# A change to a kernel

A Trainium2 kernel in Tile. Each change is traced through the code before it is run; then its result is given, and at the end why.

## The inputs

From the reference program:

~~~python
D_MODEL = 2048
BATCH = 1
SEQ = 256
DEPTH = 1
MLA_HEADS = 16
MLA_Q_RANK = 512
MLA_KV_RANK = 512
MLA_NOPE = 128
MLA_ROPE = 64
MLA_V = 128
MLA_QK_DIM = MLA_NOPE + MLA_ROPE
ROPE_THETA = 10000.0
FOX_HEADS = 16
FOX_HEAD_DIM = 128
FOX_FORGET_BIAS = 2.0
MLA_WIDTH = MLA_HEADS * MLA_V
FOX_WIDTH = FOX_HEADS * FOX_HEAD_DIM
MIX_WIDTH = MLA_WIDTH + FOX_WIDTH
Q_BLOCK = 128
PEER_HEADS = 8
PEER_QUERY_DIM = 256
PEER_HALF = PEER_QUERY_DIM // 2
PEER_N_KEYS = 128
PEER_N_EXPERTS = PEER_N_KEYS * PEER_N_KEYS
PEER_TOPK = 16
PEER_BLOCK = 128
NORM_EPS = 1e-6
IN_SPLIT_SIZES = (MLA_Q_RANK, MLA_KV_RANK, MLA_ROPE,
                  FOX_WIDTH, FOX_WIDTH, FOX_WIDTH, FOX_HEADS,
                  MLA_WIDTH, FOX_WIDTH)
IN_WIDTH = sum(IN_SPLIT_SIZES)
IN_SPLIT_POINTS = tuple(sum(IN_SPLIT_SIZES[:i + 1]) for i in range(len(IN_SPLIT_SIZES) - 1))
DEPTH_2 = 2
CHUNK = 64
LEFT_CHUNKS = 8
BAND = (LEFT_CHUNKS + 1) * CHUNK
MAX_REL = 128
N_MEM = 256
MIX_WIDTH_2 = D_MODEL
def setup_inputs(seed=0):
    out = dict(first_inputs(seed))
    for name, value in second_inputs(seed + 1).items():
        if name != "x":
            out[name + "_2"] = value
    return out
def setup_inputs(seed=0):
    import zlib
    import numpy as np
    out = dict(_drawn_inputs(seed))
    spreads = {}
    factors = {'mix_norm_g': 3.499,
     'b_gate': 6.941,
     'mla_q_latent_g': 7.222,
     'mla_kv_latent_g': 6.316,
     'mla_q_norm_g': 7.723,
     'mla_k_norm_g': 7.638,
     'fox_q_norm_g': 5.064,
     'fox_k_norm_g': 5.705,
     'mem_2': 7.218,
     'a_rel_bias_2': 8.0,
     'b_gate_w_2': 3.529,
     'b_gate_b_2': 8.0,
     'b_norm_g_2': 8.0,
     'w_mem_kv_2': 6.137}
    for name, (base, spread) in spreads.items():
        noise = np.random.default_rng([zlib.crc32(name.encode()), seed]).standard_normal(out[name].shape)
        drawn = base * np.exp(spread * noise) if base else spread * noise
        out[name] = __import__('jax').numpy.asarray(drawn.astype(out[name].dtype))
    for name, factor in factors.items():
        out[name] = (out[name] * factor).astype(out[name].dtype)
    return out
~~~

## The kernel

This version passes the check below. Parts that the changes do not touch are left out, as marked.

~~~python
import numpy as np
import concourse.bacc as _bacc
import concourse.bass as bass
import concourse.tile as tile
from concourse import bass_utils, mybir
from concourse._compat import with_exitstack
F = mybir.dt.float32
R = mybir.dt.float32r
B16 = mybir.dt.bfloat16
I32 = mybir.dt.int32
U32 = mybir.dt.uint32
AF = mybir.ActivationFunctionType
OP = mybir.AluOpType
AX = mybir.AxisListType
P = 128
D = 2048
KT = 16
NEG = -1.0e30
EPS = 1e-6
# ... lines 20 to 22 left out
SLOTS = {"b64": 24, "b512": 6, "k1": 6, "k2": 9, "k4": 21, "k16": 1}
SIZES = {"b64": 64, "b512": 512, "k1": 1024, "k2": 2048, "k4": 4096, "k16": 16384}
# ... lines 25 to 28 left out
def tile_kernel(ctx, tc, a, o):
# ... lines 30 to 36 left out
    V, S, G, PE = nc.vector, nc.scalar, nc.gpsimd, nc.tensor
    uid = [0]
    def new(shape, dt=F, cls=None):
        n = 4 if dt != B16 else 2
        for s in shape[1:]:
            n *= s
        if cls is None:
            cls = next(c for c in SIZES if SIZES[c] >= n)
        uid[0] += 1
        return ar.tile(list(shape), dt, tag=cls, bufs=SLOTS[cls], name=f"{cls}_{uid[0]}")
    def const(shape, name, dt=F):
        return cp.tile(list(shape), dt, tag=name, name=name)
    def psum(tag, shape=(P, 512), dt=F):
        uid[0] += 1
# ... lines 51 to 58 stand in the diff
            self.gen, self.done = gen, False
        def step(self):
            if not self.done:
                try:
                    next(self.gen)
                except StopIteration:
                    self.done = True
        def finish(self):
            while not self.done:
                self.step()
    def spawn(gen):
        t = Task(gen)
        tasks.append(t)
        return t
# ... lines 73 to 77 left out
    def later(n, fn):
        def gen():
            for _ in range(n):
                yield
            fn()
        return spawn(gen())
# ... lines 84 to 86 left out
    pos = [0]
# ... lines 88 to 97 left out
    def split(i):
        if i < len(srcs):
            _, kt, n = srcs[i]
            r = raws.pop(i)
            hi = wp.tile([P, kt, n], R, tag="whi", bufs=SPLIT_BUFS, name=f"whi{i}")
            lo = wp.tile([P, kt, n], R, tag="wlo", bufs=SPLIT_BUFS, name=f"wlo{i}")
            for k in parts(i, kt):
                S.copy(hi[:, k], r[:, k])
                V.tensor_sub(lo[:, k], r[:, k], hi[:, k].bitcast(F))
            splits[i] = (hi, lo)
    def nxt():
        i = pos[0]
        pos[0] += 1
        split(i + AHEAD)
        load_raw(i + AHEAD + RAW_BUFS)
        return splits.pop(i)
# ... lines 114 to 125 left out
    def sel(x, k):
        return x[k // 4][:, k % 4] if isinstance(x, list) else x[:, k]
    def chunk(src_list, xs, after, before=None, n=512):
        def fn():
            if before:
                before()
            xh, xl = xs()
            acc = [psum("acc") for _ in range(2)]
            k0, np_ = 0, len(src_list)
            for pi in range(np_):
                kt = src_list[pi][1]
                hi, lo = nxt()
                for k in range(kt):
                    for tt in range(2):
                        tk = slice(tt * P, tt * P + P)
                        mm3(acc[tt][:, :n], sel(xh, k0 + k)[:, tk], sel(xl, k0 + k)[:, tk], hi[:, k], lo[:, k],
                            pi == 0 and k == 0, pi == np_ - 1 and k == kt - 1)
                k0 += kt
                if pi == np_ - 1:
                    after(acc)
                tick()
        job(src_list, fn)
    def pieces(ap, n=512):
        return [(ap[i], 4, n) for i in range(ap.shape[0])]
    ident = const([P, P], "ident")
    identb = const([P, P], "identb", B16)
    maskb = const([P, P], "maskb", B16)
    nhalf = const([P, 16], "nhalf")
    def rstd(ss, n, inv, eps, scale=None):
        r = new([P, n])
        G.tensor_scalar(r, ss, inv, eps, op0=OP.mult, op1=OP.add)
        G.tensor_tensor(r, r, nhalf[:, :n], op=OP.pow)
        return r
    def transposes(ins, evac):
        for b0 in range(0, len(ins), 2):
            nb = min(2, len(ins) - b0)
            pt = psum("bt", (P, 2, 256))
            for b in range(nb):
                for tt in range(2):
                    PE.transpose(pt[:, b, tt * P:(tt + 1) * P], ins[b0 + b][tt], ident)
            evac(b0, nb, pt[:, :nb])
    def evac_split(hi, lo, gain=None):
        def f(b0, nb, pt):
            if gain is None:
                S.copy(hi[:, b0:b0 + nb], pt)
                V.tensor_sub(lo[:, b0:b0 + nb], pt, hi[:, b0:b0 + nb].bitcast(F))
            else:
                for b in range(nb):
                    g = gain[:, b0 + b:b0 + b + 1]
                    S.activation(hi[:, b0 + b], pt[:, b], AF.Copy, scale=g)
# ... lines 176 to 178 left out
    def square_sums(dst, src, scale):
        junk = new([P, src.shape[2]], cls="b512" if src.shape[2] <= 128 else "k2")
        for j in range(src.shape[1]):
            S.activation(junk, src[:, j], AF.Square, scale=scale, accum_out=dst[:, j:j + 1])
    def heads4(ap):
        return ap.rearrange("p (h d) -> p h d", h=4)
    def bcast(r, n):
        return r.unsqueeze(2).to_broadcast([P, r.shape[1], n])
    def log_sigmoid(x, n, parts=P):
        t, u, w = (new([parts, n]) for _ in range(3))
        V.tensor_scalar(t, x, -1.0, None, op0=OP.mult)
        V.tensor_tensor(t, t, x, op=OP.min)
# ... lines 191 to 193 left out
        V.tensor_scalar(u, t, 1.0, None, op0=OP.add)
        V.tensor_scalar(w, u, -1.0, None, op0=OP.add)
# ... lines 196 to 202 left out
        V.tensor_scalar(x, x, 0.0, None, op0=OP.min)
        V.tensor_sub(x, x, t)
    def causal_heads(parts, extra, bias, vt, y):
        prob, probT, rs = {}, {}, {}
        def scores(h):
            pp = parts(h)
            sc = psum("bs", (P, 3, P))
            for q1 in range(2):
                out = sc[:, 1:3].rearrange("p a b -> p (a b)") if q1 else sc[:, 0]
                n = 256 if q1 else P
                for i, (qT, kT) in enumerate(pp):
                    PE.matmul(out, qT[:, q1 * P:(q1 + 1) * P], kT[:, :n], start=i == 0,
                              stop=extra is None and i == len(pp) - 1)
                if extra is not None:
                    extra(h, out, sc[:, 2 if q1 else 0], n)
            src = sc
            if bias is not None:
                src = new([P, 3, P], cls="k2")
                b = bias(h)
                V.tensor_tensor(src[:, 1:3], sc[:, 1:3], b, op=OP.add)
                V.tensor_tensor(src[:, 0], sc[:, 0], b[:, 1], op=OP.add)
            m = new([P, 4])
            pr = new([P, 3, P], cls="k2")
            V.tensor_reduce(m[:, 0:1], src[:, 0], axis=AX.X, op=OP.max, negate=True)
            V.tensor_reduce(m[:, 1:2], src[:, 1:3], axis=AX.XY, op=OP.max, negate=True)
            S.activation(pr[:, 0], src[:, 0], AF.Exp, bias=m[:, 0:1], accum_out=m[:, 2:3])
            S.activation(pr[:, 1:3], src[:, 1:3], AF.Exp, bias=m[:, 1:2], accum_out=m[:, 3:4])
# ... lines 230 to 232 left out
        def trans(h):
            pr = prob.pop(h)
            pt = psum("bt", (P, 3, P))
            for i in range(3):
                PE.transpose(pt[:, i], pr[:, i], ident)
            t = new([P, 3, P], cls="k2")
            V.tensor_copy(t, pt)
            probT[h] = t
        def values(h):
            t, r = probT.pop(h), rs.pop(h)
# ... lines 243 to 246 left out
            for tt in range(2):
                S.activation(y[:, tt, h], py[:, tt], AF.Copy, scale=r[:, tt:tt + 1])
        for s in range(6):
            if s >= 2:
                values(s - 2)
            if 1 <= s <= 4:
                trans(s - 1)
            if s < 4:
                scores(s)
            yield
# ... lines 257 to 262 stand in the diff
            xh, xl = new([P, 4, 256], R), new([P, 4, 256], R)
            for k in parts(i, 4):
                load(xr[:, k], a["xT"][:, 4 * i:4 * i + 4][:, k])
                if i == 0 and k.start == 0:
                    load(gm, a["g_mix"])
                    load_raw(0)
            if i:
                load_raw(i)
            for j in range(4):
                g = gm[:, 4 * i + j:4 * i + j + 1]
                S.activation(xh[:, j], xr[:, j], AF.Copy, scale=g)
                V.scalar_tensor_tensor(xl[:, j], xr[:, j], g, xh[:, j].bitcast(F), op0=OP.mult, op1=OP.subtract)
            st["x"][0].append(xh)
            st["x"][1].append(xl)
            if i < AHEAD:
# ... lines 278 to 335 stand in the diff
        rest = 2 * PI
        for bits in (7, 11, 15, None):
            c = rest if bits is None else np.floor(rest * 2.0 ** bits) / 2.0 ** bits
            rest -= c
            V.scalar_tensor_tensor(ang, k, -float(c), ang, op0=OP.mult, op1=OP.add)
        V.tensor_scalar(ang, ang, 3.1415925, -3.1415925, op0=OP.min, op1=OP.max)
        sn, cs = new([P, 2, 32]), new([P, 2, 32])
        yield
        S.activation(sn, ang, AF.Sin)
        S.activation(t, ang, AF.Sin, scale=0.5)
        yield
# ... lines 347 to 354 stand in the diff
                    V.scalar_tensor_tensor(tb[:, tt, i], g[:, half * 32:half * 32 + 32], scale, tr[:, tt],
                                           op0=OP.mult, op1=OP.mult)
            st["rope_" + nm] = tb
    def rope(dst, src, tb, tt, nh):
        def t(i):
            return tb[:, tt, i].unsqueeze(1).to_broadcast([P, nh, 32])
        x1, x2, o1, o2 = src[:, :, 0:32], src[:, :, 32:64], dst[:, :, 0:32], dst[:, :, 32:64]
        t1 = new([P, nh, 32])
        t2 = new([P, nh, 32])
        G.tensor_tensor(t1, x1, t(0), op=OP.mult)
        G.tensor_tensor(t2, x2, t(1), op=OP.mult)
        G.tensor_tensor(o1, t1, t2, op=OP.subtract)
        t1 = new([P, nh, 32])
        t2 = new([P, nh, 32])
# ... lines 369 to 406 stand in the diff
        ssk = const([P, 2], "kpe_ss")
        lf = new([P, 2, 16])
        bf = st["b_forget"]
        for tt in range(2):
            r = st["rx"][:, tt:tt + 1]
            V.tensor_scalar(kp[:, tt, 0], acc[tt][:, 0:64], r, None, op0=OP.mult)
            V.scalar_tensor_tensor(lf[:, tt], acc[tt][:, 64:80], r, bf, op0=OP.mult, op1=OP.add)
        cum = const([16, 256], "cum")
        st["kr"], st["ssk"], st["cum"] = kr, ssk, cum
        def gen():
            yield
            for tt in range(2):
                square_sums(ssk[:, tt:tt + 1], kp[:, tt], 1.0)
                rope(kr[:, tt], kp[:, tt], st["rope_k"], tt, 1)
            yield from log_sigmoid(lf.rearrange("p a b -> p (a b)"), 32)
            yield
            pc = psum("bs", (16, 2, P))
            PE.matmul(pc[:, 0], lf[:, 0], st["tri"], start=True, stop=True)
            PE.matmul(pc[:, 1], lf[:, 0], st["ones"], start=True, stop=False)
            PE.matmul(pc[:, 1], lf[:, 1], st["tri"], start=False, stop=True)
            S.activation(cum, pc.rearrange("p a b -> p (a b)"), AF.Copy, scale=-1.0)
        spawn(gen())
    yd = dp.tile([8, P, 2, 512], F, name="yd")
    def store_y(i, y):
        later(2, lambda: load(yd[i], y.rearrange("p a h d -> p a (h d)")))
    def norm_heads(acc, ss0, inv, key, gain, extra_scale=None, rope_src=None):
        outT = new([P, 4, 256])
        st[key] = outT
        ropeT = None
# ... lines 436 to 463 stand in the diff
                    S.copy(outT[:, b0:b0 + nb], pt)
                else:
                    S.activation(outT[:, b0:b0 + nb], pt, AF.Copy, scale=gain)
            transposes([[tok[:, tt, h] for tt in range(2)] for h in range(4)], ev)
            if rope_src is not None:
                yield
                transposes([[rt[:, tt, 2 * b:2 * b + 2].rearrange("p a b -> p (a b)") for tt in range(2)]
                            for b in range(2)], lambda b0, nb, pt: V.tensor_copy(ropeT[:, b0:b0 + nb], pt))
        return spawn(gen())
    att_queue = []
    def att_runner():
        while True:
# ... lines 476 to 478 left out
            for _ in att_queue.pop(0):
                yield
    def fox(g):
        def q_after(acc):
            st["fq_task"] = norm_heads(acc, None, 1.0 / P, ("fqT", g)[0] + str(g), st["gq_fox"], st["rx"])
        def k_after(acc):
            st["fk_task"] = norm_heads(acc, None, 1.0 / P, "fkT" + str(g), None, st["rx"])
        def v_after(acc):
            vt = new([P, 2, 4, P])
            for tt in range(2):
                S.activation(vt[:, tt].rearrange("p h d -> p (h d)"), acc[tt], AF.Copy, scale=st["rx"][:, tt:tt + 1])
            def gen():
                qT, kT = st.pop("fqT" + str(g)), st.pop("fkT" + str(g))
                for t in (st["fq_task"], st["fk_task"]):
                    while not t.done:
                        yield
                y = new([P, 2, 4, P])
                def extra(h, out, diag, n):
                    PE.matmul(out, ident[:16, 4 * g + h:4 * g + h + 1].to_broadcast([16, P]), st["cum"][:, :n], start=False, stop=False)
                    PE.matmul(diag, identb, maskb, start=False, stop=True)
                yield from causal_heads(lambda h: [(qT[:, h], kT[:, h])], extra, None, vt, y)
                store_y(4 + g, y)
# ... lines 501 to 505 left out
            return spawn(wait())
        return q_after, k_after, v_after
    def q_rope_after(j):
        def after(acc):
# ... lines 510 to 513 left out
            for tt in range(2):
                S.copy(raw[:, tt].rearrange("p h d -> p (h d)"), acc[tt])
            def gen():
                for tt in range(2):
                    t = new([P, 8, 64])
                    G.tensor_tensor(t, raw[:, tt], raw[:, tt], op=OP.mult)
                    V.tensor_reduce(sq[:, tt], t, axis=AX.X, op=OP.add)
                    rope(rot[:, tt], raw[:, tt], st["rope_q"], tt, 8)
                yield
            spawn(gen())
        return after
    def mla(g):
        def q_after(acc):
            j, h0 = g // 2, 4 * (g % 2)
            rot, sq = st["qrot", j], st["qss", j]
            st["mq", g] = norm_heads(acc, lambda tt: sq[:, tt, h0:h0 + 4], 1.0 / 192, "mqT%d" % g, st["gq_mla"],
                                     None, lambda tt: rot[:, tt, h0:h0 + 4])
        def k_after(acc):
            st["mk", g] = norm_heads(acc, lambda tt: st["ssk"][:, tt:tt + 1].to_broadcast([P, 4]), 1.0 / 192,
                                     "mkT%d" % g, None, None,
                                     lambda tt: st["kr"][:, tt].to_broadcast([P, 4, 64]))
        def v_after(acc):
            vt = new([P, 2, 4, P])
            for tt in range(2):
                S.copy(vt[:, tt].rearrange("p h d -> p (h d)"), acc[tt])
            qT, qr, kT, kr = (st.pop(n % g) for n in ("mqT%d", "mqT%d_r", "mkT%d", "mkT%d_r"))
            tq, tk = st["mq", g], st["mk", g]
            def gen():
                while not (tq.done and tk.done):
                    yield
                y = new([P, 2, 4, P])
                def parts(h):
                    pr = slice(64 * (h % 2), 64 * (h % 2) + 64)
                    return [(qT[:, h], kT[:, h]), (qr[pr, h // 2], kr[pr, h // 2])]
                def extra(h, out, diag, n):
                    PE.matmul(diag, identb, maskb, start=False, stop=True)
                yield from causal_heads(parts, extra, None, vt, y)
                store_y(g, y)
            st["att", g] = spawn(gen())
        return q_after, k_after, v_after
# ... lines 554 to 563 stand in the diff
    def mla_job(g, j):
        cq, ckv = lambda: st["cq"], lambda: st["ckv"]
        if j == 0:
            chunk(pieces(a["wq_up"][g // 2:g // 2 + 1]), cq, q_rope_after(g // 2))
        elif j == 1:
            chunk(pieces(a["wq_up"][2 + g:3 + g]), cq, mla(g)[0])
        else:
            w = a["wkv_up"]
            i = g if j == 2 else 4 + g
            chunk(pieces(w[i:i + 1]), ckv, mla(g)[j - 1])
    def gate(c):
        def before():
            bg = new([P, 512])
            load(bg, row(a["b_gate"], 512, off=512 * c))
# ... lines 578 to 580 left out
        def after(acc):
            bg, y = st.pop(("gin", c))
# ... lines 583 to 585 left out
            for tt in range(2):
                V.scalar_tensor_tensor(z[:, tt], acc[tt], st["rx"][:, tt:tt + 1], bg, op0=OP.mult, op1=OP.add)
            def gen():
                S.activation(z, z, AF.Sigmoid)
                G.tensor_tensor(z, z, y, op=OP.mult)
                yield
                yield
                transposes([[z[:, tt, b * P:(b + 1) * P] for tt in range(2)] for b in range(4)],
                           evac_split(hi, lo))
            st["mT_task", c] = spawn(gen())
        chunk(pieces(w1[13 + c]), xs, after, before=before)
    def wout(kg, first=False, last=False):
        for n in range(4):
            def fn(n=n):
                if first and n == 0:
                    xa = new([P, 2, D], cls="k16")
# ... lines 602 to 604 left out
                for j in range(2):
# ... lines 606 to 614 left out
                    if j == 1:
                        xa = st["xa"]
                        for tt in range(2):
                            xc = xa[:, tt, n * 512:(n + 1) * 512]
                            V.tensor_tensor(xc, acc[tt], xc, op=OP.add)
# ... lines 620 to 623 left out
    def x_ready(n):
        if n == 0:
            st["x_ss"] = new([P, 2, 4])
            st["h2"] = ([], [])
            gf = const([P, KT], "g_ffn")
# ... lines 629 to 633 left out
        def gen():
            yield
            junk = new([P, 512])
            for tt in range(2):
                S.activation(junk, xa[:, tt, n * 512:(n + 1) * 512], AF.Square, accum_out=st["x_ss"][:, tt, n:n + 1])
            transposes([[xa[:, tt, (4 * n + b) * P:(4 * n + b + 1) * P] for tt in range(2)] for b in range(4)],
                       evac_split(hi, lo, st["g_ffn"][:, 4 * n:4 * n + 4]))
            if n == 3:
                ss = new([P, 2])
                V.tensor_reduce(ss, st["x_ss"], axis=AX.X, op=OP.add)
                r = rstd(ss, 2, 1.0 / D, EPS)
                rh = const([P, 2], "rh")
                G.tensor_copy(rh, r)
                st["rh"] = rh
                load(xd, xa)
            yield
        st["xr", n] = spawn(gen())
# ... lines 651 to 653 left out
    for g in range(1, 4):
        for j in range(3):
            mla_job(*small.pop(0))
            fox_job(g, j)
    for c in range(4, 8):
        mla_job(*small.pop(0))
        gate(c)
    mla_job(*small.pop(0))
# ... lines 662 to 671 left out
    xd = dp.tile([P, 2, D], F, name="xd")
    slot = {}
    def peer_start():
# ... lines 675 to 677 left out
        io = const([P, P], "iota")
        load(io, row(a["c_iota"], P))
        st["sk"], st["iota"] = sk, io
        for nm in ("s", "i"):
            slot[nm] = new([P, 2, KT, 16], cls="k2")
        t = new([P, 3, 2, P])
        for i, nm in enumerate(("i1", "i2", "gt")):
            slot[nm] = t[:, i]
    def peer_q(c):
        def after(acc):
            tok = new([P, 2, 512])
            for tt in range(2):
                S.activation(tok[:, tt], acc[tt], AF.Copy, scale=st["rh"][:, tt:tt + 1])
            qT = new([P, 4, 256])
            def gen():
                yield
                transposes([[tok[:, tt, b * P:(b + 1) * P] for tt in range(2)] for b in range(4)],
                           lambda b0, nb, pt: S.copy(qT[:, b0:b0 + nb], pt))
                yield
                scs = []
                for tt in range(2):
                    p4 = psum("bs", (P, 4, P))
                    for b in range(4):
                        PE.matmul(p4[:, b], qT[:, b, tt * P:(tt + 1) * P], st["sk"][c // 2][:, 4 * (c % 2) + b],
                                  start=True, stop=True)
                    sc = new([P, 4, P])
                    S.copy(sc, p4)
                    scs.append(sc)
                yield
                for tt in range(2):
                    for b in range(4):
                        top16(slot["s"][:, tt, 4 * c + b], slot["i"][:, tt, 4 * c + b], scs[tt][:, b], P)
                        if b % 2:
                            yield
            st["pq", c] = spawn(gen())
        chunk(pieces(a["w_peer_q"][c]), lambda: st["h2"], after, before=peer_start if c == 0 else None)
    def top16(val, idx, src, n):
        iu = new([P, 16], U32)
        rest = new([P, n])
        V.max(val[:, 0:8], src)
        V.max_index(iu[:, 0:8], val[:, 0:8], src)
        V.match_replace(rest, val[:, 0:8], src, -3.0e38)
# ... lines 720 to 722 left out
    def route():
# ... lines 724 to 729 left out
        for tt in range(2):
            s, ix = slot["s"][:, tt], slot["i"][:, tt]
            ts, tp = new([P, 8, 16]), new([P, 8, 16])
            for h in range(8):
                cand = new([P, 16, 16])
                V.tensor_tensor(cand, s[:, 2 * h].unsqueeze(2).to_broadcast([P, 16, 16]),
                                s[:, 2 * h + 1].unsqueeze(1).to_broadcast([P, 16, 16]), op=OP.add)
# ... lines 737 to 739 left out
            V.tensor_scalar(hi, tp, 1.0 / 16, -0.46875, op0=OP.mult, op1=OP.add)
            V.tensor_scalar(hi, hi, 12582912.0, None, op0=OP.add)
            V.tensor_scalar(hi, hi, 12582912.0, None, op0=OP.subtract)
            V.scalar_tensor_tensor(lo, hi, -16.0, tp, op0=OP.mult, op1=OP.add)
            i16 = st["iota"][:, :16]
            for which, sel, nm in ((0, hi, "i1"), (1, lo, "i2")):
                for h0 in range(0, 8, 2):
                    eq = new([P, 2, 16, 16], cls="k2")
                    V.tensor_tensor(eq, sel[:, h0:h0 + 2].unsqueeze(3).to_broadcast([P, 2, 16, 16]),
                                    i16.unsqueeze(1).unsqueeze(1).to_broadcast([P, 2, 16, 16]), op=OP.is_equal)
                    src = ix.rearrange("p (h c) k -> p h c k", c=2)[:, h0:h0 + 2, which]
                    G.tensor_tensor(eq, eq, src.unsqueeze(2).to_broadcast([P, 2, 16, 16]), op=OP.mult)
                    V.tensor_reduce(slot[nm][:, tt, 16 * h0:16 * h0 + 32].rearrange("p (h k) -> p h k", h=2), eq,
                                    axis=AX.X, op=OP.add)
# ... lines 754 to 756 left out
            V.tensor_tensor(ts, ts, nm8.unsqueeze(2).to_broadcast([P, 8, 16]), op=OP.add)
            S.activation(ts, ts, AF.Exp)
            V.tensor_reduce(sm, ts, axis=AX.X, op=OP.add)
            V.reciprocal(sm, sm)
            V.tensor_tensor(slot["gt"][:, tt].rearrange("p (h k) -> p h k", h=8), ts,
                            sm.unsqueeze(2).to_broadcast([P, 8, 16]), op=OP.mult)
            yield
            pt = psum("bt", (P, 3, P))
            for i, nm in enumerate(("i1", "i2", "gt")):
                PE.transpose(pt[:, i], slot[nm][:, tt], ident)
# ... lines 767 to 769 left out
            S.copy(ghT[:, tk], pt[:, 2])
            V.tensor_sub(glT[:, tk], pt[:, 2], ghT[:, tk].bitcast(F))
            yield
            for tb in range(4 * tt, 4 * tt + 4):
                stage = new([P, P, 32])
                ohs = None
                for t0 in list(range(32 * tb, 32 * tb + 32, 4)) + [None]:
                    prev, ohs = ohs, None
                    if t0 is not None:
                        ohs = (t0, *(new([P, 4, P], R) for _ in range(3)))
                        io = st["iota"]
                        for j in range(4):
                            t = t0 + j
                            G.tensor_scalar(ohs[1][:, j], io, sT["i1"][:, t:t + 1], None, op0=OP.is_equal)
                            for dst, g in ((ohs[2], ghT.bitcast(F)), (ohs[3], glT)):
                                V.tensor_scalar(dst[:, j], io, sT["i2"][:, t:t + 1], g[:, t:t + 1],
                                                op0=OP.is_equal, op1=OP.mult)
                    if prev is not None:
# ... lines 788 to 793 left out
                        S.copy(stage[:, :, q:q + 4], pg.rearrange("p j i -> p i j"))
                    if t0 is not None:
# ... lines 796 to 798 left out
    def expert_u(c):
        def after(acc):
            tok = new([P, 2, 512])
            for tt in range(2):
                V.tensor_scalar(tok[:, tt], acc[tt], st["rh"][:, tt:tt + 1], None, op0=OP.mult)
            aT = new([P, 4, 256])
            def gen():
                yield
                transposes([[tok[:, tt, b * P:(b + 1) * P] for tt in range(2)] for b in range(4)],
                           lambda b0, nb, pt: S.activation(aT[:, b0:b0 + nb], pt, AF.Gelu))
                yield
                yield
                load(ad[c], aT.rearrange("p a b -> p (a b)"))
            st["u", c] = spawn(gen())
        def before():
# ... lines 814 to 819 left out
        chunk(pieces(a["peer_u"][c]), lambda: st["h2"], after, before=before)
# ... lines 821 to 826 left out
    def gate_mul(c):
        at, gt = st.pop(("vin", c))
# ... lines 829 to 831 left out
        S.copy(hi, at)
        V.tensor_sub(lo, at, hi.bitcast(F))
        st["w", c] = (hi, lo)
    def expert_v(c0, last):
        for n in range(4):
            def fn(n=n):
                if n == 0 and c0 == 0:
                    st["xa"] = new([P, 2, D], cls="k16")
                    load(st["xa"], xd)
                if n == 0 and not last:
                    gate_in(c0 + 2)
                    gate_in(c0 + 3)
                if n in (2, 3) and not last:
                    gate_mul(c0 + n)
                acc = [psum("acc") for _ in range(2)]
                for j in range(2):
                    wh, wl = st["w", c0 + j]
# ... lines 849 to 854 left out
                    if j == 1:
                        xa = st["xa"]
                        for tt in range(2):
                            xc = xa[:, tt, n * 512:(n + 1) * 512]
                            V.tensor_tensor(xc, acc[tt], xc, op=OP.add)
# ... lines 860 to 865 left out
            job([(a["peer_v"][c0 + j, n], 4, 512) for j in range(2)], fn)
    def mem_tile(j):
# ... lines 868 to 872 left out
        S.copy(hi, raw)
        G.tensor_tensor(lo, raw, hi.bitcast(F), op=OP.subtract)
        st["mem"][0].append(hi)
        st["mem"][1].append(lo)
    def x2_ready(n, plain=True):
# ... lines 878 to 882 left out
        def gen():
            yield
            transposes([[xa[:, tt, (4 * n + b) * P:(4 * n + b + 1) * P] for tt in range(2)] for b in range(4)],
                       evac_split(hi, lo))
            yield
        return spawn(gen())
    def to_heads(key, scale):
        def after(acc):
            tok = new([P, 2, 512])
            outT = new([P, 4, 256])
            st[key] = outT
            for tt in range(2):
                S.activation(tok[:, tt], acc[tt], AF.Copy, scale=scale)
            def gen():
                yield
                transposes([[tok[:, tt, b * P:(b + 1) * P] for tt in range(2)] for b in range(4)],
                           lambda b0, nb, pt: V.tensor_copy(outT[:, b0:b0 + nb], pt))
            st[key + "_task"] = spawn(gen())
        return after
    def to_tokens(key):
        def after(acc):
            vt = new([P, 2, 4, P])
            st[key] = vt
            for tt in range(2):
                S.copy(vt[:, tt].rearrange("p h d -> p (h d)"), acc[tt])
        return after
    def mem_kv(l):
        chunk(pieces(a["w_mem_kv"][l, 0]), lambda: st["mem"], to_heads("memk", 1.0))
        chunk(pieces(a["w_mem_kv"][l, 1]), lambda: st["mem"], to_tokens("memv"))
    def gate_logits(l):
        def after(acc):
            tok = new([P, 2, 16])
            for tt in range(2):
                S.copy(tok[:, tt], acc[tt])
# ... lines 917 to 920 left out
            load(gb, row(a["gate_b"], 256, off=256 * l))
            def gen():
                yield
                pt = psum("bt", (16, 2, P))
                for tt in range(2):
                    PE.transpose(pt[:, tt], tok[:, tt], ident)
                lrT = new([16, 2, P])
                V.tensor_copy(lrT, pt)
                yield
                pl = psum("bs", (P, 2, 256))
                for tt in range(2):
                    PE.matmul(pl[:, tt], lrT[:, tt], gw, start=True, stop=True)
                V.tensor_tensor(lg, pl, gb.unsqueeze(1).to_broadcast([P, 2, 256]), op=OP.add)
                f = lg.rearrange("p a b -> p (a b)")
                yield from log_sigmoid(f, 512)
                V.tensor_scalar(f, f, 1.0 / 16, None, op0=OP.mult)
            st["lg_task"] = spawn(gen())
        return after
    def gla(l):
# ... lines 940 to 943 left out
        def gen():
            while not (tq.done and tl.done):
                yield
            ws = new([P, 4, 8, P], cls="k16")
# ... lines 948 to 953 left out
            load(gg, row(a["b_norm_g"], P, off=P * l))
            ss = new([P, 2, 4])
            yield
            for hp in range(2):
                kx = new([P, P])
                for tt in range(2):
# ... lines 960 to 970 left out
                    V.tensor_tensor(qf, f, q.unsqueeze(1).to_broadcast([P, 8, P]), op=OP.mult)
                    V.tensor_tensor(f, f, k.unsqueeze(1).to_broadcast([P, 8, P]), op=OP.mult)
                    if tt == 0:
                        G.tensor_copy(kx, f[:, 7])
                    yield
                    for e in range(2):
# ... lines 977 to 986 left out
                        V.tensor_reduce(at, prod.rearrange("p l i -> p i l"), axis=AX.X, op=OP.add)
                        if tt:
# ... lines 989 to 991 left out
                            S.copy(ax, px)
# ... lines 993 to 997 left out
                        S.copy(y[:, tt, h], po)
                        S.activation(at, po, AF.Square, accum_out=ss[:, tt, h:h + 1])
            r = rstd(ss.rearrange("p a b -> p (a b)"), 8, 1.0 / P, EPS)
            for tt in range(2):
                V.tensor_tensor(y[:, tt], y[:, tt], bcast(r[:, 4 * tt:4 * tt + 4], P), op=OP.mult)
                G.tensor_tensor(y[:, tt], y[:, tt], gg.unsqueeze(1).to_broadcast([P, 4, P]), op=OP.mult)
        st["y_task", 2] = spawn(gen())
    def band(l, g):
# ... lines 1006 to 1009 left out
        def gen():
            while not (tq.done and tk.done):
                yield
            bs = new([P, 4, 2, P])
            load(bs, a["a_bias"][l, :, 4 * g:4 * g + 4])
            yield from causal_heads(lambda h: [(qT[:, h], kT[:, h])], None, lambda h: bs[:, h], vt, y)
        st["y_task", g] = spawn(gen())
    def memory(l):
# ... lines 1018 to 1021 left out
        def gen():
            while not (tq.done and tk.done):
                yield
            pend = {}
            for s in range(6):
                if s >= 2:
                    h = s - 2
                    pT, r = pend.pop(("t", h))
                    py = psum("bs", (P, 2, P))
                    for tt in range(2):
                        for m in range(2):
                            PE.matmul(py[:, tt], pT[:, 2 * tt + m], vt[:, m, h], start=m == 0, stop=m == 1)
                    for tt in range(2):
                        S.activation(y[:, tt, h], py[:, tt], AF.Copy, scale=r[:, tt:tt + 1])
                if 1 <= s <= 4:
                    h = s - 1
                    pr, r = pend.pop(("p", h))
                    pt = psum("bt", (P, 4, P))
                    for i in range(4):
                        PE.transpose(pt[:, i], pr[:, i // 2, (i % 2) * P:(i % 2) * P + P], ident)
                    pT = new([P, 4, P])
                    V.tensor_copy(pT, pt)
                    pend["t", h] = (pT, r)
                if s < 4:
                    h = s
                    sc = psum("bs", (P, 2, 256))
                    for tt in range(2):
                        PE.matmul(sc[:, tt], qT[:, h, tt * P:tt * P + P], kT[:, h], start=True, stop=True)
                    m, r = new([P, 4]), new([P, 2])
                    V.tensor_reduce(m[:, 0:2], sc, axis=AX.X, op=OP.max, negate=True)
                    pr = new([P, 2, 256])
                    for tt in range(2):
                        S.activation(pr[:, tt], sc[:, tt], AF.Exp, bias=m[:, tt:tt + 1], accum_out=m[:, 2 + tt:3 + tt])
                    V.reciprocal(r, m[:, 2:4])
                    pend["p", h] = (pr, r)
                yield
# ... lines 1058 to 1071 left out
            def gen():
                yield
                transposes([[z[:, tt, b * P:(b + 1) * P] for tt in range(2)] for b in range(4)], evac_split(hi, lo))
# ... lines 1075 to 1082 left out
        def gen():
            xa, mv = st["xa"], st["stats"]
            ag, nb = new([P, 2, 2]), new([P, 2])
            for tt in range(2):
                V.bn_aggr(ag[:, tt], mv[:, tt])
            r = rstd(ag[:, :, 1], 2, 1.0, LN_EPS)
            V.scalar_tensor_tensor(nb, ag[:, :, 0], -1.0, r, op0=OP.mult, op1=OP.mult)
            for n in range(4):
                gb = st.pop(("gb", n))
                for tt in range(2):
                    xc = xa[:, tt, n * 512:(n + 1) * 512]
                    S.activation(xc, xc, AF.Identity, scale=r[:, tt:tt + 1], bias=nb[:, tt:tt + 1])
                    V.tensor_tensor(xc, xc, gb[:, 0], op=OP.mult)
                    V.tensor_tensor(xc, xc, gb[:, 1], op=OP.add)
                    if l == 1:
                        load(o[:, tt, n * 512:(n + 1) * 512], xc)
                if l == 0:
                    yield
                    x2_ready(n)
            if l == 0:
                yield
                load(xd, xa)
# ... lines 1105 to 1134 left out
    def layer(l):
# ... lines 1136 to 1143 left out
        def to_pairs(acc, b, scale):
            tok, outT = new([P, 2, 256]), st["bqk"]
            for tt in range(2):
                S.activation(tok[:, tt], acc[tt][:, 0:256], AF.Copy, scale=scale)
            def gen():
                yield
                transposes([[tok[:, tt, i * P:(i + 1) * P] for tt in range(2)] for i in range(2)],
                           lambda b0, nb, pt: V.tensor_copy(outT[:, b + b0:b + b0 + nb], pt))
# ... lines 1152 to 1185 left out
    for c0 in range(0, 32, 2):
# ... lines 1187 to 1190 left out
def prep(inp):
# ... lines 1192 to 1208 left out
    d["w1"] = tiles(w[:, np.concatenate(cols)])
# ... lines 1210 to 1219 left out
    gq, gk = f("mla_q_norm_g")[0], f("mla_k_norm_g")[0]
# ... lines 1221 to 1234 left out
    half = lambda m: ca(m.reshape(2, 4, 4, 128, -1).transpose(0, 1, 3, 2, 4))
# ... lines 1236 to 1275 left out
~~~

## The check

Each version is built for the chip and then run in the instruction-level simulator with its race detector on. The run must end, and the outputs must be finite and agree with the reference within bounds. A version can fail by a data race, a semaphore race, a deadlock, NaN or inf, wrong values, a read of memory that it has not written, or a refusal by the build. The simulator fills memory that was never written with NaN and refuses most reads of bytes that still belong to an earlier tile. Tile gives a tile its slot at its first write; tiles of one tag take their slots in the order in which the code first writes them, while other ready work may be reordered; a deadlock over slots is found when the kernel is built.

## Change 1, to the kernel above

~~~diff
--- before.py
+++ after.py
@@ -51,8 +51,8 @@
         return ps.tile(list(shape), dt, tag=tag, bufs=4 if tag == "acc" else 2, name=f"{tag}_{uid[0]}")
     def row(ap, n, off=0, parts=P):
         return bass.AP(tensor=ap.tensor, offset=off, ap=[[0, parts], [1, n]])
-    def load(dst, src):
-        nc.sync.dma_start(dst, src)
+    def load(dst, src, q=None):
+        (q or nc.sync).dma_start(dst, src)
     tasks = []
     class Task:
         def __init__(self, gen):
@@ -257,6 +257,7 @@
     st = {}
     def start():
         gm = const([P, KT], "g_mix")
+        V.memset(nhalf, -0.5)
         st["x"] = ([], [])
         for i in range(4):
             xr = new([P, 4, 256])
@@ -278,58 +279,57 @@
                 split(i)
         load_raw(4)
     def start2():
+        q = nc.gpsimd
+        xt = new([P, 2, D], cls="k16")
+        st["xt0"] = xt
+        for tt in range(2):
+            load(xt[:, tt], a["x"][:, tt])
+        for nm, shape in (("g_lat", [P, 8]), ("g_heads", [P, 8])):
+            st[nm] = const(shape, nm)
+            load(st[nm], a[nm], q)
+        load(ident, a["c_ident"], q)
+        tmp = new([P, 192])
+        st["pos"], st["freq"] = new([P, 2], I32), tmp[:, 160:192]
+        load(st["pos"], a["positions"], q)
+        load(st["freq"], row(a["c_freq"], 32), q)
+        for i, nm in enumerate(("q", "k")):
+            st["g_rope_" + nm] = tmp[:, 64 * i:64 * i + 64]
+            load(st["g_rope_" + nm], row(a["g_rope_" + nm], 64), q)
+        st["b_forget"] = const([P, 16], "b_forget")
+        load(st["b_forget"], row(a["b_forget"], 16), q)
+        st["causal"] = new([P, P])
+        load(st["causal"], a["c_causal"], q)
+        st["tri"], st["ones"] = const([P, P], "tri"), const([P, P], "ones")
+        load(st["tri"], a["c_tri"], q)
         spawn(start2_gen())
     def start2_gen():
-        load(ident, a["c_ident"])
-        V.memset(nhalf, -0.5)
-        V.tensor_copy(identb, ident)
-        xt = new([P, 2, D], cls="k16")
-        ss = new([P, 2])
-        for tt in range(2):
-            load(xt[:, tt], a["x"][:, tt])
-        part = new([P, 2, 4])
+        xt = st["xt0"]
         rx = const([P, 2], "rx")
         st["rx"] = rx
-        yield
+        ss, part = new([P, 2]), new([P, 2, 4])
         for tt in range(2):
             square_sums(part[:, tt], heads4(xt[:, tt]), 1.0)
             yield
         V.tensor_reduce(ss, part, axis=AX.X, op=OP.add)
         r = rstd(ss, 2, 1.0 / D, EPS)
         G.tensor_copy(rx, r)
-        mk = new([P, P])
-        load(mk, a["c_causal"])
-        V.tensor_copy(maskb, mk)
-        gk = const([P, 8], "g_heads")
-        load(gk, a["g_heads"])
+        V.memset(st["ones"], 1.0)
+        V.tensor_copy(identb, ident)
+        V.tensor_copy(maskb, st.pop("causal"))
+        gk = st["g_heads"]
         st["gq_mla"], st["gq_fox"] = const([P, 1], "gq_mla"), const([P, 1], "gq_fox")
-        V.tensor_mul(st["gq_mla"], gk[:, 0:1], gk[:, 1:2])
-        V.tensor_scalar(st["gq_mla"], st["gq_mla"], 192.0 ** -0.5, None, op0=OP.mult)
-        V.tensor_mul(st["gq_fox"], gk[:, 2:3], gk[:, 3:4])
-        V.tensor_scalar(st["gq_fox"], st["gq_fox"], 128.0 ** -0.5, None, op0=OP.mult)
-        gl = const([P, 8], "g_lat")
-        load(gl, a["g_lat"])
-        st["g_lat"] = gl
-        tri = const([P, P], "tri")
-        load(tri, a["c_tri"])
-        ones = const([P, P], "ones")
-        V.memset(ones, 1.0)
-        bf = const([P, 16], "b_forget")
-        load(bf, row(a["b_forget"], 16))
-        st["b_forget"] = bf
-        st["tri"], st["ones"] = tri, ones
-        st["xt0"] = xt
+        for nm, i, d in (("gq_mla", 0, 192.0), ("gq_fox", 2, 128.0)):
+            V.tensor_mul(st[nm], gk[:, i:i + 1], gk[:, i + 1:i + 2])
+            V.tensor_scalar(st[nm], st[nm], d ** -0.5, None, op0=OP.mult)
     def rope_tables():
         spawn(rope_tables_gen())
     def rope_tables_gen():
-        pi = new([P, 2], I32)
-        load(pi, a["positions"])
-        pf, fr = new([P, 2]), new([P, 32])
-        V.tensor_copy(pf, pi)
-        load(fr, row(a["c_freq"], 32))
+        pf, fr = new([P, 2]), st["freq"]
+        V.tensor_copy(pf, st["pos"])
         ang, k, t = new([P, 2, 32]), new([P, 2, 32]), new([P, 2, 32])
         for tt in range(2):
             V.tensor_scalar(ang[:, tt], fr, pf[:, tt:tt + 1], None, op0=OP.mult)
+        yield
         magic = 12582912.0
         V.tensor_scalar(k, ang, 0.5 / PI, magic, op0=OP.mult, op1=OP.add)
         V.tensor_scalar(k, k, magic, None, op0=OP.subtract)
@@ -347,8 +347,7 @@
         V.tensor_mul(cs, t, t)
         V.tensor_scalar(cs, cs, -2.0, 1.0, op0=OP.mult, op1=OP.add)
         for nm, scale in (("q", 192.0 ** -0.5), ("k", 1.0)):
-            g = new([P, 64])
-            load(g, row(a["g_rope_" + nm], 64))
+            g = st["g_rope_" + nm]
             tb = const([P, 2, 4, 32], "rope_" + nm)
             for tt in range(2):
                 for i, (half, tr) in enumerate(((0, cs), (1, sn), (0, sn), (1, cs))):
@@ -369,38 +368,36 @@
         G.tensor_tensor(t1, x1, t(2), op=OP.mult)
         G.tensor_tensor(t2, x2, t(3), op=OP.mult)
         G.tensor_tensor(o2, t1, t2, op=OP.add)
-    def latent(which):
+    def latent_cols(which, c0, c1):
         def after(acc):
-            ss, part = new([P, 2]), new([P, 2, 2])
+            if c0 == 0:
+                st[which + "_tok"] = new([P, 2, 512])
+            tok = st[which + "_tok"]
+            for tt in range(2):
+                S.activation(tok[:, tt, c0:c1], acc[tt][:, 0:c1 - c0], AF.Copy, scale=st["rx"][:, tt:tt + 1])
+            if c1 < 512:
+                return
             if "lat" not in st:
                 st["lat"] = new([P, 2, 2, 4, 256], R, cls="k16")
             hi, lo = (st["lat"][:, which == "ckv", i] for i in range(2))
             st[which] = (hi, lo)
-            halves = [t if isinstance(t, tuple) else (t[:, 0:256], t[:, 256:512]) for t in acc]
             def gen():
+                ss = new([P, 2])
+                yield
+                square_sums(ss, tok, 1.0)
+                r = rstd(ss, 2, 1.0 / 512, EPS)
+                yield
                 for tt in range(2):
-                    for i, t in enumerate(halves[tt]):
-                        square_sums(part[:, tt, i:i + 1], t.unsqueeze(1), st["rx"][:, tt:tt + 1])
-                V.tensor_reduce(ss, part, axis=AX.X, op=OP.add)
-                r = rstd(ss, 2, 1.0 / 512, EPS)
-                G.tensor_mul(r, r, st["rx"])
-                yield
-                tok = new([P, 2, 512])
-                for tt in range(2):
-                    n = 0
-                    for t in halves[tt]:
-                        w = t.shape[1]
-                        V.tensor_scalar(tok[:, tt, n:n + w], t, r[:, tt:tt + 1], None, op0=OP.mult)
-                        n += w
+                    V.tensor_scalar(tok[:, tt], tok[:, tt], r[:, tt:tt + 1], None, op0=OP.mult)
                 yield
                 g = st["g_lat"][:, 0:4] if which == "cq" else st["g_lat"][:, 4:8]
                 transposes([[tok[:, tt, b * P:(b + 1) * P] for tt in range(2)] for b in range(4)],
                            evac_split(hi, lo, g))
-            st[which + "_task"] = spawn(gen())
+            spawn(gen())
         return after
     def kv_after(acc):
+        latent_cols("ckv", 296, 512)(acc)
         kpe_after([t[:, 216:296] for t in acc])
-        latent("ckv")([(half["a"][tt][:, 0:296], acc[tt][:, 0:216]) for tt in range(2)])
     def kpe_after(acc):
         kp = const([P, 2, 1, 64], "kpe")
         kr = const([P, 2, 1, 64], "kpe_rot")
@@ -436,28 +433,28 @@
         if rope_src is not None:
             ropeT = new([P, 2, 256])
             st[key + "_r"] = ropeT
+        tok = new([P, 2, 4, P])
+        for tt in range(2):
+            f = tok[:, tt].rearrange("p h d -> p (h d)")
+            if extra_scale is None:
+                S.copy(f, acc[tt])
+            else:
+                S.activation(f, acc[tt], AF.Copy, scale=extra_scale[:, tt:tt + 1])
         def gen():
             ss = new([P, 8])
-            for tt in range(2):
-                square_sums(ss[:, tt * 4:tt * 4 + 4], heads4(acc[tt]),
-                            1.0 if extra_scale is None else extra_scale[:, tt:tt + 1])
+            yield
+            square_sums(ss, tok.rearrange("p a h d -> p (a h) d"), 1.0)
             if ss0 is not None:
                 for tt in range(2):
                     G.tensor_tensor(ss[:, tt * 4:tt * 4 + 4], ss[:, tt * 4:tt * 4 + 4], ss0(tt), op=OP.add)
             r = rstd(ss, 8, inv, EPS)
-            r2 = r
-            if extra_scale is not None:
-                for tt in range(2):
-                    G.tensor_scalar(r[:, tt * 4:tt * 4 + 4], r[:, tt * 4:tt * 4 + 4],
-                                    extra_scale[:, tt:tt + 1], None, op0=OP.mult)
-            yield
-            tok = new([P, 2, 4, P])
-            for tt in range(2):
-                V.tensor_tensor(tok[:, tt], heads4(acc[tt]), bcast(r2[:, tt * 4:tt * 4 + 4], P), op=OP.mult)
+            yield
+            for tt in range(2):
+                V.tensor_tensor(tok[:, tt], tok[:, tt], bcast(r[:, tt * 4:tt * 4 + 4], P), op=OP.mult)
             if rope_src is not None:
                 rt = new([P, 2, 4, 64])
                 for tt in range(2):
-                    G.tensor_tensor(rt[:, tt], rope_src(tt), bcast(r2[:, tt * 4:tt * 4 + 4], 64), op=OP.mult)
+                    G.tensor_tensor(rt[:, tt], rope_src(tt), bcast(r[:, tt * 4:tt * 4 + 4], 64), op=OP.mult)
             yield
             def ev(b0, nb, pt):
                 if gain is None:
@@ -554,10 +551,9 @@
     jobs.append(start)
     xs = lambda: st["x"]
     w1 = a["w1"]
-    chunk(pieces(w1[0]), xs, latent("cq"))
+    chunk(pieces(w1[0]), xs, latent_cols("cq", 0, 512))
     jobs.insert(1, start2)
-    half = {}
-    chunk(pieces(a["w1s"][0], 296), xs, lambda acc: half.update(a=acc), before=rope_tables, n=296)
+    chunk(pieces(a["w1s"][0], 296), xs, latent_cols("ckv", 0, 296), before=rope_tables, n=296)
     chunk(pieces(a["w1s"][1], 296), xs, kv_after, n=296)
     def fox_job(g, j):
         chunk(pieces(w1[1 + 3 * g + j]), xs, fox(g)[j])
~~~

### Trace

1. The diff, in order.
   - `load` gains a queue argument `q`.
   - `start` now does `V.memset(nhalf, -0.5)`.
   - `start2` issues its loads at once: `xt` (tag k16) on sync, and the rest on gpsimd. These are `g_lat`, `g_heads`, `ident`, `pos`, a 192-column `tmp` (k1), `b_forget`, `causal` (b512) and `tri`.
   - `start2_gen` loses its loads and its first yield.
   - `rope_tables_gen` reads `st["pos"]`, `st["freq"]` and slices of `tmp`, and gains a yield.
   - `latent` becomes `latent_cols`, which evacuates PSUM at once into `tok` (k4) scaled by `rx`.
   - `norm_heads` evacuates into `tok` at once, and its gen has one more stage.
   - The dict `half` and the `_task` entries go. The jobs use columns 0:512, 0:296 and 296:512.

2. Queue and operands. The gpsimd loads are software-generated DMAs. The Trainium skill (DMA) ties only the plain transpose to the hardware queues, and casts or accumulates to gpsimd. None of these loads transposes; their destinations are SBUF tiles and their sources DRAM, as in the old loads. `positions` lands in an I32 tile as before. `row(...)` keeps its step-0 source dimension, and a source may repeat. Legal.

3. Who writes `nhalf` before `rstd`? `start` is job 0 and runs `V.memset(nhalf, -0.5)`; the first `rstd` is in `start2_gen`. Tile orders Vector before GpSimd on that tile. Closed.

4. Is `rx` written before the first new read? `latent_cols("cq", 0, 512)` reads `st["rx"][:, tt:tt + 1]` inside `after`, which the chunk calls at `pi == np_ - 1`, before that piece's `tick()`. The x lists hold 4 tiles of 4 k each, so 16 k over kt=4 is 4 pieces.
   - Tick after piece 0: `rx` is named and `square_sums` runs for tt=0.
   - Tick after piece 1: tt=1.
   - Tick after piece 2: `V.tensor_reduce(ss, part...)`, `rstd`, `G.tensor_copy(rx, r)`.
   - Piece 3: `after(acc)` reads `rx`.

   With the old leading yield the copy would have fallen in the fourth tick, too late; that yield is gone. The body of `tick` is left out; one step per task per tick is the reading that fits `Task.step`. The margin is exactly zero ticks, but the write precedes the read.

5. The remaining reads of constants. `identb` and `maskb` are written in the third tick from `ident` and `causal`, both loaded in `start2`. `ones` is named in `start2` and set by memset in that tick; its first matmul is in the kpe gen, after two more chunks. `gq_mla` and `gq_fox` come from `g_heads`, loaded. `g_lat` is read in the latent gen, loaded. `b_forget` is read in `kpe_after`, loaded. Each name has a writer.

6. Bounds of `tmp`: g_rope_q occupies 0:64, g_rope_k 64:128, freq 160:192. Columns 128:160 are unwritten; does anything read them? The reads go through the three slices only. Its 768 bytes take one of 6 k1 slots until the tables are done, and no long-lived k1 tile appears in between.

7. Are the rope tables ready for `rope`? The gen is spawned by `before` of the 296-column chunk. Ticks 0 to 3 of that chunk do angles, range reduction, Sin, then tables. The four steps finish with that chunk. `kpe_after` spawns its gen a whole chunk later, and `rope_k` exists by then.

8. Column arithmetic. The first small chunk puts `acc[:, 0:296]` in tok 0:296 and returns, since 296 < 512. The second puts width 216, `acc[:, 0:216]`, in tok 296:512. `kpe_after` takes 216:296, which is 80 columns, read as 0:64 and 64:80. All 512 columns are written before `square_sums(ss, tok, 1.0)`. The first chunk's `acc` is no longer held across the second, so pressure on the 4 acc buffers falls.

9. Values. Old: squares with scale rx, then r times rx applied to raw acc. New: tok = acc·rx, squares with scale 1, then r only. The products agree, with eps inside at the same scale. In `norm_heads`, `tok.rearrange("p a h d -> p (a h) d")` has 8 rows of 128. Sum j = 4·tt + h fills `ss[:, j]`, matching `r[:, tt * 4:tt * 4 + 4]`. With `extra_scale` None the path is a plain copy. For mla, ss0 is added before `rstd` and rope parts are multiplied by the same r. Equal.

10. Are cq and ckv written before the mla chunks read them? The gen now needs four steps: allocate, squares, scale, transposes. For cq that ends in the next chunk. For ckv it starts in the last tick of the second small chunk and ends three ticks on. The job list between there and the first mla job is partly left out. The printed loop for g = 1 to 3 suggests fox group 0 stands there, but that is not printed. Whether anything used the removed `_task` names is not printed either; the printed `mla_job` does not.

11. Does the longer norm task delay attention? Fox: three yields, so step 0 is in the last k tick and steps 1 to 3 in the next three ticks, done before `v_after`. Mla with rope: five steps. Step 0 is in its own tick, and steps 1 to 4 are in the four-piece job that follows. The tasks finish before the v job, so attention and the stores to `yd` keep their ticks.

12. Can k4 (21 slots) deadlock, since tok now lives from `after` until the transposes? x holds 8. Worst printed place: the last mla k job between gates 6 and 7. There are x 8, hi/lo of gates 4 and 5 making 4, gate 6's z, hi, lo making 3, mqT 1, tok 1, and the next gate's y 1, so 18 of 21. Some gate lines are left out, but the increase from this change is at most about one tile there. In the fox loop a fox tok and an mla tok can coexist; qT and kT of an attention free after its fourth step, which keeps that total lower. It closes with slots over.

13. Tags k16, b512 and b64. k16 has one slot: `xt` is written first and last read in tick 1, then `lat` is first written by the cq transposes. The order is consistent. b512 has 6: `causal` frees in tick 2; the tables hold ang, k, t, sn, cs, which is 5, where old code also held fr and g. The norm junk is 512 bytes as before. b64 has 24, with mostly short tiles.

14. PSUM access: reads of `acc` are now ScalarE copies right after the last matmul. The Trainium skill (PSUM) warns of collisions of two engines in one bank; Tile orders same-bank pairs. In `kv_after` ScalarE and VectorE both read the same acc tile, which Tile serializes likewise.

15. Weighing. No fault has been found. The riskiest new access is the read of `rx` in `latent_cols("cq", 0, 512)`, closed by `G.tensor_copy(rx, r)` in the tick after piece 2. Residual doubt lies in the hidden users of the `_task` names and in the k4 count. The forecast is a pass.

Verdict before the run: it passes the check (chance of passing: 85 in 100).

### Result

The version passed the check.

## Why change 1 passed

A near version read memory that it had not written, or went out of bounds:

~~~text
RuntimeError: Attempt to read data for sbuf tensor rx_215 (id: 44) accessed memory that's uninitialized
~~~

From that version to this one:

~~~diff
--- before.py
+++ after.py
@@ -283,4 +283,6 @@
         xt = new([P, 2, D], cls="k16")
         st["xt0"] = xt
+        for tt in range(2):
+            load(xt[:, tt], a["x"][:, tt])
         for nm, shape in (("g_lat", [P, 8]), ("g_heads", [P, 8])):
             st[nm] = const(shape, nm)
@@ -306,7 +308,4 @@
         st["rx"] = rx
         ss, part = new([P, 2]), new([P, 2, 4])
-        for tt in range(2):
-            load(xt[:, tt], a["x"][:, tt])
-        yield
         for tt in range(2):
             square_sums(part[:, tt], heads4(xt[:, tt]), 1.0)
~~~

The tightest place is the ScalarE copy in `latent_cols("cq", 0, 512)`, which takes `st["rx"][:, tt:tt + 1]` as its scale. `chunk` calls `after(acc)` at `pi == np_ - 1`, before that piece's `tick()`. The inputs give 16 k-tiles in 4 pieces, so only three ticks come first.

`start2_gen` now needs exactly three steps: squares for tt=0, squares for tt=1, then the reduction, `rstd` and `G.tensor_copy(rx, r)`. The copy is therefore written into the program before piece 3's read, and Tile orders the pair.

The near version put the two `xt` loads and a bare `yield` ahead of the squares. That used tick 0, moved the squares to ticks 1 and 2, and moved the copy to the tick after `after(acc)`. The name `st["rx"]` already existed, so nothing failed in Python, but no write of the tile preceded the read. The message names that tile: `sbuf tensor rx_215` "accessed memory that's uninitialized". Dropping the `yield` restores the order; the loads moved into `start2` only start earlier.

The rule comes from the code and the message: a dependency exists only on a write that the code has already issued. The body of `tick` is left out; one step per task per tick fits both runs.

The trace in hindsight. The forecast was right. Step 4 decided it: it counted three ticks before piece 3's `after(acc)`, put `G.tensor_copy(rx, r)` in the third, and said that with the old leading yield it would come too late. The near run shows exactly that. Step 4 assumed the left-out `tick`; step 10 rested on an unprinted job list and on unseen users of the `_task` names; step 12's 18 of 21 k4 slots is an estimate across left-out gate and attention lines. The pass settles those doubts for the build and the simulator: no missing name, no slot deadlock. It does not confirm the figure 18, and a chip run is not run.

To carry over. When generator stages are interleaved with chunk callbacks and a consumer is moved to the callback itself, count the producer's yields against the ticks before that callback; a single extra yield can place the first write after the read.
